# A change to a kernel

A Trainium2 kernel in raw Bass. Each change is traced through the code before it is run; then its result is given, and at the end why.

## The inputs

From the reference program:

~~~python
D_MODEL = 1024
BATCH = 1
SEQ = 128
DEPTH = 1
DEC_BATCH = 1
DEC_SEQ = 512
PAST_LEN = 128
GRID_W = 64
N_HEADS = 6
HEAD_DIM = 64
V_DIM = 2 * HEAD_DIM
ATTN_QK_WIDTH = N_HEADS * 2 * HEAD_DIM
ATTN_V_WIDTH = N_HEADS * V_DIM
N_FOURIER_GROUPS = 4
FOURIER_GROUP_DIM = 64
FOURIER_WIDTH = N_FOURIER_GROUPS * FOURIER_GROUP_DIM
IN_WIDTH = 2 * ATTN_QK_WIDTH + ATTN_V_WIDTH + FOURIER_WIDTH + 2 * D_MODEL
N_EXPERTS = 16
CAPACITY_FACTOR = 2
D_FF = 2816
ROPE_THETA = 10000.0
Q_BLOCK = 128
EPS = 1e-6
SUBLN_EPS = 1e-5
N_MOD = 6
kernel_name = 'hybrid_diffusion_diffattn_fnet_ec'
_drawn_inputs = setup_inputs
def setup_inputs(seed: int = 0) -> dict:
    key = jax.random.key(seed)
    ks = jax.random.split(key, 32)
    f32 = jnp.float32
    nrm = lambda k, shape, s: jax.random.normal(k, shape, f32) * s
    return {
        'x_prompt': nrm(ks[0], (BATCH, SEQ, D_MODEL), 1.0),
        'x_sample': nrm(ks[1], (DEC_BATCH, DEC_SEQ, D_MODEL), 1.0),
        'c': nrm(ks[2], (DEC_BATCH, D_MODEL), 1.0),
        'cache_k': nrm(ks[3], (DEC_BATCH, DEPTH, N_HEADS, PAST_LEN, 2 * HEAD_DIM), 1.0),
        'cache_v': nrm(ks[4], (DEC_BATCH, DEPTH, N_HEADS, PAST_LEN, V_DIM), 1.0),
        'c_ctx': nrm(ks[5], (D_MODEL,), 1.0),
        'w_mod': nrm(ks[6], (DEPTH, D_MODEL, N_MOD * D_MODEL), 0.5 * D_MODEL ** -0.5),
        'b_mod': nrm(ks[7], (DEPTH, N_MOD * D_MODEL), 0.02),
        'g_pre_mix': 1.0 + nrm(ks[8], (DEPTH, D_MODEL), 0.02),
        'g_post_mix': 1.0 + nrm(ks[9], (DEPTH, D_MODEL), 0.02),
        'g_pre_ffn': 1.0 + nrm(ks[10], (DEPTH, D_MODEL), 0.02),
        'g_post_ffn': 1.0 + nrm(ks[11], (DEPTH, D_MODEL), 0.02),
        'w_in': nrm(ks[12], (DEPTH, D_MODEL, IN_WIDTH), D_MODEL ** -0.5),
        'lam_q1': nrm(ks[13], (DEPTH, HEAD_DIM), 0.1),
        'lam_k1': nrm(ks[14], (DEPTH, HEAD_DIM), 0.1),
        'lam_q2': nrm(ks[15], (DEPTH, HEAD_DIM), 0.1),
        'lam_k2': nrm(ks[16], (DEPTH, HEAD_DIM), 0.1),
        'g_subln': 1.0 + nrm(ks[17], (DEPTH, V_DIM), 0.02),
        'w_proj_attn': nrm(ks[18], (DEPTH, ATTN_V_WIDTH, D_MODEL), ATTN_V_WIDTH ** -0.5),
        'w_proj_fourier': nrm(ks[19], (DEPTH, FOURIER_WIDTH, D_MODEL), FOURIER_WIDTH ** -0.5),
        'w_out': nrm(ks[20], (DEPTH, D_MODEL, D_MODEL), D_MODEL ** -0.5),
        'w_router': nrm(ks[21], (DEPTH, D_MODEL, N_EXPERTS), D_MODEL ** -0.5),
        'w_gate': nrm(ks[22], (DEPTH, N_EXPERTS, D_MODEL, D_FF), D_MODEL ** -0.5),
        'w_up': nrm(ks[23], (DEPTH, N_EXPERTS, D_MODEL, D_FF), D_MODEL ** -0.5),
        'w_down': nrm(ks[24], (DEPTH, N_EXPERTS, D_FF, D_MODEL), D_FF ** -0.5),
    }
def setup_inputs(seed=0):
    import zlib
    import numpy as np
    out = dict(_drawn_inputs(seed))
    spreads = {}
    factors = {'g_post_ffn': 8.0, 'lam_k1': 2.902, 'lam_k2': 2.874, 'g_subln': 3.295}
    for name, (base, spread) in spreads.items():
        noise = np.random.default_rng([zlib.crc32(name.encode()), seed]).standard_normal(out[name].shape)
        drawn = base * np.exp(spread * noise) if base else spread * noise
        out[name] = __import__('jax').numpy.asarray(drawn.astype(out[name].dtype))
    for name, factor in factors.items():
        out[name] = (out[name] * factor).astype(out[name].dtype)
    return out
~~~

## The kernel

This version passes the check below. Parts that the changes do not touch are left out, as marked.

~~~python
from contextlib import ExitStack
import math
import numpy as np
import concourse.bass as bass
from concourse import mybir
F32 = mybir.dt.float32
F32R = mybir.dt.float32r
U32 = mybir.dt.uint32
I32 = mybir.dt.int32
ALU = mybir.AluOpType
ACT = mybir.ActivationFunctionType
AXX = mybir.AxisListType.X
P = 128
D = 1024
KD = D // P
LAT = 512
CTX = 128
TOK = LAT + CTX
NT = TOK // P
NL = LAT // P
H = 6
DH = 64
QKV = H * 2 * DH
HALF = QKV // 2
FW = 256
FD = 64
KEYS = P + LAT + CTX
E_ = 16
# ... lines 29 to 32 left out
CL = 2 * LAT // E_
# ... lines 34 to 39 stand in the diff
SUB_EPS = 1e-5
# ... lines 41 to 45 left out
def constants():
    tok = np.arange(LAT)
    half = DH // 4
# ... lines 49 to 52 left out
    rope = np.stack([cos.reshape(LAT, DH), sin.reshape(LAT, DH)], 1)
    def dft(n):
        a = 2 * np.pi * (np.outer(np.arange(n), np.arange(n)) % n) / n
        return np.cos(a), np.sin(a)
    def seq(n):
        c, s = dft(n)
# ... lines 59 to 71 stand in the diff
        def at(name, off, shape, dt=F32):
            return nc.alloc_sbuf_tensor_at(name, shape, dt, offset=SB0 + off)
        def sem(name):
            return ctx.enter_context(nc.semaphore(name))
        ps = ctx.enter_context(nc.psum_tensor("ps", [P, 8, 512], F32))
# ... lines 77 to 80 left out
        d_ring = [at(f"d_ring{i}", D0 + i * 4096, [P, D]) for i in range(DR)]
# ... lines 82 to 89 stand in the diff
        xn = at("xn", 52224, [P, NT, D])
# ... lines 91 to 96 stand in the diff
        dftc = at("dftc", 124928, [P, 2, CTX])
        chan = at("chan", 125952, [P, 256])
        w_pa = at("w_pa", 93184, [P, H, D])
        w_pf = at("w_pf", 117760, [P, 2, D])
        rope = at("rope", 126976, [P, NL, 2, DH])
        zr = [at(f"zr{i}", 129024 + i * 1536, [P, HALF]) for i in range(3)]
        zt = at("zt", 133632, [P, HALF])
# ... lines 104 to 110 left out
        row = [at(f"row{i}", B0 + 8192 + i * 4096, [P, D]) for i in range(2)]
        h2T = [at(f"h2T{i}", B0 + 16384 + i * 4096, [P, KD, P]) for i in range(2)]
        fin = at("fin", 0, [P, NT, D])
# ... lines 114 to 121 stand in the diff
        pr = [at(f"pr{i}", 126976 + i * 2560, [P, TOK]) for i in range(3)] + [at("pr3", M0, [P, TOK])]
        am = [at(f"am{i}", M0 + 2560 * (1 + i), [P, TOK]) for i in range(2)]
        aT = [at(f"aT{i}", M0 + 2560 * (3 + i), [P, TOK]) for i in range(2)]
        on = [at(f"on{i}", M0 + 12800 + 512 * i, [P, P]) for i in range(2)]
# ... lines 126 to 137 left out
        hid = at("hid", E0 + 11776, [CT, 256])
# ... lines 139 to 142 left out
        w_hi = at("w_hi", E0 + 22528, [P, WB, 2, 512], F32R)
        w_lo = at("w_lo", E0 + 22528 + WB * 4096, [P, WB, 2, 512], F32R)
        work = at("work", E0 + 22528, [E_, LAT])
        topv = at("topv", E0 + 24576, [E_, CT])
        topi = at("topi", E0 + 24896, [E_, CT], U32)
        topf = at("topf", E0 + 25216, [E_, CT])
        S0 = [E0 + 53248]
        def small(name, shape, dt=F32):
# ... lines 151 to 160 stand in the diff
        mhalf = small("mhalf", [P, 1])
        gsub = small("gsub", [P, 1])
        ssx, rsx = small("ssx", [P, NT]), small("rsx", [P, NT])
        ssy, rsy = small("ssy", [P, NT]), small("rsy", [P, NT])
        ss2, rs2 = small("ss2", [P, NT]), small("rs2", [P, NT])
        lsum, lexp, nlam = small("lsum", [P, 2]), small("lexp", [P, 2]), small("nlam", [P, 1])
        lneg, lden, lrec = small("lneg", [P, NT]), small("lden", [P, NT]), small("lrec", [P, NT])
        aff = [small(f"aff{i}", [P, E_]) for i in range(2)]
        work_c = small("work_c", [E_, CTX])
        idxT = small("idxT", [CT, E_], I32)
        gT = small("gT", [CT, E_])
        idx_g, idx_s = small("idx_g", [CT, 1], I32), small("idx_s", [CT, 1], I32)
# ... lines 173 to 188 stand in the diff
        t_done, t_ev = sem("t_done"), sem("t_ev")
        nk_stored, nv_stored = sem("nk_stored"), sem("nv_stored")
        g_done, g_ev, fm_done, fm_ev = sem("g_done"), sem("g_ev"), sem("fm_done"), sem("fm_ev")
        s_done, negm_ready, p_ready, a_ready = sem("s_done"), sem("negm_ready"), sem("p_ready"), sem("a_ready")
        aT_done, aT_ev, pv_done, o_sq, on_ready, oT_done, oT_ev = (
            sem(n) for n in ("aT_done", "aT_ev", "pv_done", "o_sq", "on_ready", "oT_done", "oT_ev"))
        mg_done, sig_done, mg_ev = sem("mg_done"), sem("sig_done"), sem("mg_ev")
        gg_done, gg_ev = sem("gg_done"), sem("gg_ev")
        y_done, y_sq, y_used, x1_ready, x1_sq, x2_ready, x2_T = (
            sem(n) for n in ("y_done", "y_sq", "y_used", "x1_ready", "x1_sq", "x2_ready", "x2_T"))
        h2_a, h2_v, lg_done, lneg_ready, lexp_ready, aff_ready, affT_done, affT_used = (
            sem(n) for n in ("h2_a", "h2_v", "lg_done", "lneg_ready", "lexp_ready", "aff_ready", "affT_done", "affT_used"))
        x2_stored = [sem(f"x2_stored{i}") for i in range(2)]
        top_ready, topT_done, idx_ready = sem("top_ready"), sem("topT_done"), sem("idx_ready")
# ... lines 203 to 208 left out
        idxg_set, idxs_set, gathered, scattered = (
            sem(n) for n in ("idxg_set", "idxs_set", "gathered", "scattered"))
        pool_turn = sem("pool_turn")
        xeT_done, xeT_ev, sil_ready, hid_ready, hidT_done, yr_ready = (
            sem(n) for n in ("xeT_done", "xeT_ev", "sil_ready", "hid_ready", "hidT_done", "yr_ready"))
        ld_fin = [sem(f"ld_fin{t}") for t in range(NT)]
        gg2_done, gg2_ev, f_sq, f_ready, out_stored = (
            sem(n) for n in ("gg2_done", "gg2_ev", "f_sq", "f_ready", "out_stored"))
        o_rows = sem("o_rows")
        x_rs, o_rs, y_rs, x1_rs, f_rs = (sem(n) for n in ("x_rs", "o_rs", "y_rs", "x1_rs", "f_rs"))
# ... lines 219 to 240 stand in the diff
        items = [(h, t) for h in range(H) for t in range(NT)]
# ... lines 242 to 252 stand in the diff
                return gu
# ... lines 254 to 279 left out
        def unit_src(unit):
            kind, s, q = unit
            if kind == "d":
                return d_ring[(2 * s + q) % DR][:, :]
# ... lines 284 to 331 stand in the diff
                    c0 = 3 * QKV + FW + g * D + j * 256
                    sp.dma_start(gate_w[j][:, g, :, :],
                                 w_in[:, c0:c0 + 256].rearrange("(k p) n -> p k n", p=P)).then_inc(ld_gate[j], 16)
            sp.wait_ge(mg_done, 8)
            sp.dma_start(wo_sb[:, :, :], w_out.rearrange("(k p) n -> p k n", p=P)).then_inc(ld_wo, 16)
# ... lines 337 to 380 left out
            for t in range(NT):
                sp.wait_ge(f_ready, t + 1)
                dst = y_prompt[0] if t == NL else y_sample[0, t * P:(t + 1) * P]
# ... lines 384 to 388 left out
        def _(pool):
            steps = [0]
            def link(ins):
                steps[0] += 1
                ins.then_inc(p_chain, 1)
                pool.wait_ge(p_chain, steps[0])
            def rstd(out, ss, n, eps):
# ... lines 396 to 401 stand in the diff
                pool.wait_ge(x_sq, i + 1)
                rstd(rsx[:, t:t + 1], ssx[:, t:t + 1], D, EPS).then_inc(x_rs, 1)
            for t in range(NT):
                pool.dma_start(ysum_dram[t * P:(t + 1) * P, :], zero[:, :]).then_inc(scattered, 16)
# ... lines 406 to 461 left out
            pool.wait_ge(scattered, 16 * (NT + E_))
            for t in range(NT):
                pool.wait_ge(f_sq, t + 1)
                rstd(rsx[:, t:t + 1], ssx[:, t:t + 1], D, EPS).then_inc(f_rs, 1)
        @block.tensor
# ... lines 467 to 538 stand in the diff
                    if g >= 3:
                        pe.wait_ge(g_ev, g - 2)
                    mm(ps[:, 4 + g % 3, 0:256], fT[:, c, t * P:(t + 1) * P], chan[:, :], True, True).then_inc(g_done, 1)
                    g += 1
            pe.wait_ge(g_ev, 2 * NT)
            wait_unit(pe, len(UNITS) - 1)
# ... lines 545 to 572 left out
            def trans_a(i):
                h, t = items[i]
                n = 1 if t == NL else 5
                pe.wait_ge(a_ready, i + 1)
                if i >= 1:
# ... lines 578 to 584 stand in the diff
                pe.wait_ge(aT_ev, i + 1)
# ... lines 586 to 588 left out
                for j, s in enumerate(slots):
                    last = mm(ps[:, 6, 0:P], aT[i % 2][:, j * P:(j + 1) * P],
                              vr[:, s, h * P:(h + 1) * P], j == 0, j == len(slots) - 1)
                last.then_inc(pv_done, 1)
            def trans_o(i):
# ... lines 594 to 600 stand in the diff
                if 2 <= i < NITEM + 2:
# ... lines 602 to 608 left out
            for m in range(KD):
                if m % 2 == 0:
                    pe.wait_ge(ld_gate[m // 2], 32)
                cols = slice((m % 2) * P, (m % 2 + 1) * P)
# ... lines 613 to 625 left out
            pe.wait_ge(mg_ev, 2 * KD)
# ... lines 627 to 633 stand in the diff
            def out_proj(i):
                t = TILES[i]
                if i == 0:
                    pe.wait_ge(ld_wo, 16)
# ... lines 638 to 645 left out
            def x2_T_(i):
                pe.wait_ge(x2_ready, i + 1)
                if i >= 1:
                    pe.wait_ge(h2_a, i)
# ... lines 650 to 656 stand in the diff
                    pe.wait_ge(ld_wr, 16)
# ... lines 658 to 664 left out
            def aff_T(i):
                t = TILES[i]
                pe.wait_ge(aff_ready, i + 1)
# ... lines 668 to 674 stand in the diff
                if 1 <= i < NT + 1:
                    x2_T_(i - 1)
                if 2 <= i < NT + 2:
                    router(i - 2)
# ... lines 679 to 686 stand in the diff
                pe.wait_ge(w_hi_ready, unit_no(e, n) + 1)
# ... lines 688 to 703 left out
            def hid_T(e, s):
                pe.wait_ge(hid_ready, val(e, NS, s + 1))
# ... lines 706 to 712 stand in the diff
# ... lines 713 to 718 left out
            def tokens_T(e):
                pe.wait_ge(gathered, val(e, 16, 16))
                if not is_first(e):
# ... lines 722 to 728 stand in the diff
# ... lines 729 to 762 left out
# ... lines 763 to 822 stand in the diff
            for c in range(2):
                act.wait_ge(fm_done, c + 3)
                act.activation(fmT[:, c, LAT:TOK], ps[:, 2 + c, 0:CTX], ACT.Copy).then_inc(fm_ev, 1)
            def exps(i):
                w = CTX if items[i][1] == NL else P + LAT
                for c in range(2):
# ... lines 829 to 833 left out
                    act.activation(pr[n % 4][:, 0:w], ps[:, b:b + 2, :].rearrange("p b n -> p (b n)")[:, 0:w], ACT.Exp,
                                   bias=negm[:, n:n + 1], accum_out=psumr[:, n:n + 1]).then_inc(p_ready, 1)
# ... lines 836 to 991 left out
        def _(dve):
            steps = [0]
            def link(ins):
# ... lines 995 to 1046 stand in the diff
                                  cos, ALU.mult)
# ... lines 1048 to 1052 left out
                for x in range(2):
                    last = dve.tensor_tensor(t5[:, :, :, x, :], b5[:, :, :, 1 - x, :],
# ... lines 1055 to 1066 stand in the diff
                    dve.tensor_copy(Gs[:, t, c, :], ps[:, 4 + g % 3, 0:256]).then_inc(g_ev, 1)
# ... lines 1068 to 1237 left out
            for t in range(NT):
# ... lines 1239 to 1241 left out
                dve.tensor_tensor(fout[:, t, :], fout[:, t, :], x1[:, t, :], ALU.add).then_inc(f_ready, 1)
_INS = ["x_prompt", "x_sample", "c", "cache_k", "cache_v", "c_ctx", "w_mod", "b_mod", "g_pre_mix", "g_post_mix",
# ... lines 1244 to 1246 left out
def kernel(**inputs):
    import concourse.bacc as _bacc
# ... lines 1249 to 1257 stand in the diff
    outs = [nc.dram_tensor(f"out_{i}", s, F32, kind="ExternalOutput").ap() for i, s in enumerate(_OUTS)]
# ... lines 1259 to 1261 left out
~~~

## The check

Each version is built for the chip and then run in the instruction-level simulator with its race detector on. The run must end, and the outputs must be finite and agree with the reference within bounds. A version can fail by a data race, a semaphore race, a deadlock, NaN or inf, wrong values, a read of memory that it has not written, or a refusal by the build. The simulator fills memory that was never written with NaN and refuses most reads of bytes that still belong to an earlier tile.

## Change 1, to the kernel above

~~~diff
--- before.py
+++ after.py
@@ -34,6 +34,7 @@
 CC = 2 * CTX // E_
 CT = CL + CC
 NMOD = 6
+NMB = NMOD * D // 512
 GRID_W = 64
 LAM_INIT = 0.8 - 0.6 * math.exp(-0.3 * 0)
 EPS = 1e-6
@@ -59,13 +60,32 @@
         return np.stack([c, s], 1) / math.sqrt(n * FD)
     c, s = dft(FD)
     chan = np.concatenate([np.kron(np.eye(2), c), np.kron(np.eye(2), -s)], 1)
-    return {"rope": rope, "dftl": seq(LAT), "dftc": seq(CTX), "chan": chan, "eye": np.eye(P)}
+    rope = rope.reshape(NL, P, 2 * DH).transpose(1, 0, 2)
+    return {"rope": rope, "dftl": seq(LAT), "dftc": seq(CTX), "chan": chan}
+def small_columns(i):
+    def col(v):
+        return np.asarray(v, dtype=np.float32).reshape(-1, P).T
+    parts = [np.eye(P, dtype=np.float32)]
+    parts += [col(i[n]) for n in ("b_mod", "g_pre_mix", "g_post_mix", "g_pre_ffn", "g_post_ffn", "c", "c_ctx", "g_subln")]
+    return np.concatenate(parts, 1)
+def lam_rows(i):
+    lam = np.concatenate([np.asarray(i[n])[0] for n in ("lam_q1", "lam_k1", "lam_q2", "lam_k2")])
+    return np.tile(lam, (P, 1))
+def router_blocks(w_router):
+    return np.asarray(w_router)[0].reshape(KD, P, E_).transpose(1, 0, 2).reshape(P, KD * E_)
+def cached_keys(cache_k):
+    return np.asarray(cache_k)[0, 0].transpose(2, 0, 1)
+def cached_values(cache_v):
+    return np.asarray(cache_v)[0, 0].transpose(1, 0, 2).reshape(P, QKV)
 def gate_up_blocks(w_gate, w_up):
     both = np.stack([np.asarray(w_gate)[0], np.asarray(w_up)[0]])
     both = both.reshape(2, E_, 2, KD // 2, P, NS, 256).transpose(1, 5, 2, 4, 3, 0, 6)
     return np.ascontiguousarray(both).reshape(E_, NCH, P, 2048)
+def modulation_blocks(w_mod):
+    blocks = np.asarray(w_mod)[0].reshape(KD, P, NMB, 512).transpose(2, 1, 0, 3)
+    return np.ascontiguousarray(blocks).reshape(NMB, P, KD * 512)
 def program(nc, a, o):
-    w_mod, w_in, w_out = a["w_mod"][0], a["w_in"][0], a["w_out"][0]
+    w_mod, w_in, w_out = a["w_mod_blocks"], a["w_in"][0], a["w_out"][0]
     w_gu, w_down = a["w_gu"], a["w_down"][0]
     y_prompt, y_sample, new_k, new_v = o
     with ExitStack() as ctx:
@@ -82,8 +102,7 @@
         RING = D0 + DR * 4096
         x1 = at("x1", RING, [P, NT, D])
         E0 = RING + NT * D * 4
-        zero = at("zero", 0, [P, D])
-        lamv = at("lamv", 4096, [P, 4, DH])
+        zero = at("zero", 98304, [P, D])
         qT = at("qT", 0, [P, H, TOK])
         kT = at("kT", 15360, [P, H, KEYS])
         vr = at("vr", 33792, [P, 6, QKV])
@@ -91,6 +110,8 @@
         oT = at("oT", 52224, [P, H, TOK])
         fmT = at("fmT", 67584, [P, 2, TOK])
         hT = at("hT", 72704, [P, KD, TOK])
+        mrow1 = [at(f"mrow1_{i}", 46080 + i * 2048, [P, 512]) for i in range(2)]
+        mrow2 = [at(f"mrow2_{i}", 52224 + i * 2048, [P, 512]) for i in range(2)]
         fT = at("fT", 93184, [P, 2, TOK])
         Gs = at("Gs", 98304, [P, NT, 2, 256])
         dftl = at("dftl", 108544, [P, NL, 2, LAT])
@@ -114,8 +135,9 @@
         fout = at("fout", 20480, [P, NT, D])
         ggrow2 = at("ggrow2", 40960, [P, 2, D])
         slab = [at(f"slab{i}", E0 + i * 16384, [P, KD, 512]) for i in range(3)]
-        prow = at("prow", E0 + 49152, [97, P])
-        ck_rows = at("ck_rows", E0 + 49152 + 512, [P, QKV])
+        slab_x = at("slab_x", 0, [P, KD, 512])
+        lamv = at("lamv", E0 + 49152, [P, 4 * DH])
+        sil_w = at("sil_w", E0 + 50176, [P, KD, 32])
         wo_sb = at("wo_sb", E0, [P, KD, D])
         M0 = E0 + 32768
         mT = at("mT", M0, [P, KD, TOK])
@@ -151,10 +173,9 @@
             off = S0[0]
             S0[0] += (int(np.prod(shape[1:])) * 4 + 31) // 32 * 32
             return at(name, off, shape, dt)
-        ident = small("ident", [P, P])
+        par = small("par", [P, 225])
+        ident, pT = par[:, 0:P], par[:, P:P + 97]
         w_r = small("w_r", [P, KD, E_])
-        pT = small("pT", [P, 97])
-        sil_c = small("sil_c", [P, 2, KD])
         modT = small("modT", [P, NMOD * KD, 2])
         A1, A2 = small("A1", [P, 2, KD]), small("A2", [P, 2, KD])
         GG1, GG2 = small("GG1", [P, 2, KD]), small("GG2", [P, 2, KD])
@@ -173,16 +194,18 @@
         assert SB0 + S0[0] <= 229344, S0[0]
         G_PRE_MIX, G_POST_MIX, G_PRE_FFN, G_POST_FFN, C_COL = 48, 56, 64, 72, 80
         SH1, SC1, GT1, SH2, SC2, GT2 = (KD * i for i in range(NMOD))
-        ld_eye, ld_par, ld_lam, ld_tab, ld_cache, ld_dft, ld_wr, ld_wp, ld_wo = (
-            sem(n) for n in ("ld_eye", "ld_par", "ld_lam", "ld_tab", "ld_cache", "ld_dft", "ld_wr", "ld_wp", "ld_wo"))
+        ld_par, ld_lam, ld_tab, ld_cache, ld_dft, ld_wr, ld_wp, ld_wo = (
+            sem(n) for n in ("ld_par", "ld_lam", "ld_tab", "ld_cache", "ld_dft", "ld_wr", "ld_wp", "ld_wo"))
         ld_x = [sem(f"ld_x{t}") for t in range(NT)]
         ld_slab = [sem(f"ld_slab{i}") for i in range(3)]
+        ld_slab_x = sem("ld_slab_x")
         ld_gate = [sem(f"ld_gate{i}") for i in range(4)]
-        par_T, par_ready, silu_ready = sem("par_T"), sem("par_ready"), sem("silu_ready")
+        silu_ready = sem("silu_ready")
         x_sq, xn_ready = sem("x_sq"), sem("xn_ready")
         lam_sum, lam_exp, lam_ready = sem("lam_sum"), sem("lam_exp"), sem("lam_ready")
         zero_set = sem("zero_set")
         xT_lat, xT_ctx = sem("xT_lat"), sem("xT_ctx")
+        sil_zero, mrow_done, mrow_ready, mod_summed = (sem(n) for n in ("sil_zero", "mrow_done", "mrow_ready", "mod_summed"))
         mod_done, mod1_ready, mod2_ready = sem("mod_done"), sem("mod1_ready"), sem("mod2_ready")
         h_even, h_odd = sem("h_even"), sem("h_odd")
         z_done, z_act, z_dve = sem("z_done"), sem("z_act"), sem("z_dve")
@@ -219,22 +242,39 @@
         p_chain = sem("p_chain")
         v_chain = sem("v_chain")
         x_mul, x_add = sem("x_mul"), sem("x_add")
-        MOD1 = [(w_mod, 512 * i, 512) for i in range(4)]
-        MOD2 = [(w_mod, 512 * i, 512) for i in range(4, 12)]
+        N_M1 = 4
         INP = [(w_in, 3 * QKV, FW), (w_in, QKV, HALF), (w_in, QKV + HALF, HALF), (w_in, 0, HALF), (w_in, HALF, HALF),
                (w_in, 2 * QKV, HALF), (w_in, 2 * QKV + HALF, HALF)]
-        SLABS = MOD1 + INP + MOD2
-        N_IN, N_MOD2 = len(MOD1), len(MOD1) + len(INP)
-        UNITS = [("f", N_IN, c, t) for c in range(2) for t in (0, NL)]
+        FLOW = [("mod", i) for i in range(N_M1)]
+        left = list(range(N_M1, NMB))
+        for n, many in enumerate((0, 1, 1, 2, 2, 2, 0)):
+            FLOW += [("in", n)] + [("mod", left.pop(0)) for _ in range(many)]
+        assert not left
+        def slab_no(kind, i):
+            n = FLOW.index((kind, i))
+            return n if n < N_M1 - 1 else n - 1
+        def slab_of(kind, i):
+            return slab_x if (kind, i) == ("mod", N_M1 - 1) else slab[slab_no(kind, i) % 3]
+        UNITS = [("f", 0, c, t) for t in (0, NL) for c in range(2)]
         for n, kind in enumerate("kkqqvv"):
-            UNITS += [(kind, N_IN + 1 + n, n % 2, t) for t in range(NT)]
+            UNITS += [(kind, 1 + n, n % 2, t) for t in range(NT)]
+        def bank(u):
+            return (6, 7, 4, 5)[u] if u < 4 else u % 4
         ev_of, counts = [], {"a": 0, "v": 0}
         for kind, _, _, t in UNITS:
             who = "v" if kind in "qk" and t < NL else "a"
             counts[who] += 1
             ev_of.append((who, counts[who]))
         QK = [u for u, x in enumerate(UNITS) if x[0] in "qk"]
-        NTR = len(QK) + 2
+        MOD_AT, MOD_T_AT = {}, {}
+        behind, slot = 0, 0
+        for kind, i in FLOW[N_M1:]:
+            if kind == "in":
+                behind, slot = max(u for u, x in enumerate(UNITS) if x[1] == i), 0
+            else:
+                MOD_AT[behind + slot] = [i]
+                MOD_T_AT[behind + slot + 1] = [i]
+                slot += 1
         def wait_unit(eng, u):
             who, n = ev_of[u]
             eng.wait_ge(z_act if who == "a" else z_dve, n)
@@ -242,11 +282,11 @@
         TILES = [NL] + list(range(NL))
         def cond(t):
             return 1 if t == NL else 0
-        def slab_multiplied(eng, n):
-            if N_IN <= n < N_MOD2:
-                eng.wait_ge(z_done, max(u for u, x in enumerate(UNITS) if x[1] == n) + 1)
+        def slab_multiplied(eng, kind, i):
+            if kind == "in":
+                eng.wait_ge(z_done, max(u for u, x in enumerate(UNITS) if x[1] == i) + 1)
             else:
-                eng.wait_ge(mod_done, n + 1 if n < N_IN else n + 1 - len(INP))
+                eng.wait_ge(mrow_done, i + 1)
         def step_units(s):
             gu = [("gu", s, q) for q in range(KD // 2)]
             if s == 0:
@@ -284,48 +324,53 @@
             return gu_ring[:, (2 * s + q // 2) % GUR, q % 2, :]
         def unit_dst(buf, slot):
             return buf[:, slot, :, :].rearrange("p a n -> p (a n)")
-        def loaded(eng, n):
-            eng.wait_ge(ld_slab[n % 3], 16 * (n // 3 + 1))
+        def loaded(eng, kind, i):
+            if (kind, i) == ("mod", N_M1 - 1):
+                eng.wait_ge(ld_slab_x, 16)
+            else:
+                n = slab_no(kind, i)
+                eng.wait_ge(ld_slab[n % 3], 16 * (n // 3 + 1))
         block = ctx.enter_context(nc.Block())
         @block.sync
         def _(sp):
-            sp.dma_start(ident[:, :], a["eye"]).then_inc(ld_eye, 16)
+            sp.dma_start(par[:, :], a["small"]).then_inc(ld_par, 16)
             for t in TILES:
                 src = a["x_prompt"][0] if t == NL else a["x_sample"][0, t * P:(t + 1) * P]
                 sp.dma_start(x1[:, t, :], src).then_inc(ld_x[t], 16)
-            par = [(a["b_mod"], 0, 48), (a["g_pre_mix"], 48, 8), (a["g_post_mix"], 56, 8), (a["g_pre_ffn"], 64, 8),
-                   (a["g_post_ffn"], 72, 8), (a["c"], 80, 8)]
-            for v, r, n in par:
-                sp.dma_start(prow[r:r + n, :], v.rearrange("o (k p) -> (o k) p", p=P)).then_inc(ld_par, 16)
-            sp.dma_start(prow[88:96, :], a["c_ctx"].rearrange("(k p) -> k p", p=P)).then_inc(ld_par, 16)
-            sp.dma_start(prow[96:97, :], a["g_subln"]).then_inc(ld_par, 16)
-            def load_slab(n):
-                w, c0, cols = SLABS[n]
+            def load_slab(kind, i):
+                if (kind, i) == ("mod", N_M1 - 1):
+                    sp.dma_start(slab_x[:, :, :].rearrange("p k n -> p (k n)"), w_mod[i]).then_inc(ld_slab_x, 16)
+                    return
+                n = slab_no(kind, i)
                 if n >= 3:
-                    slab_multiplied(sp, n - 3)
-                sp.dma_start(slab[n % 3][:, :, 0:cols],
-                             w[:, c0:c0 + cols].rearrange("(k p) n -> p k n", p=P)).then_inc(ld_slab[n % 3], 16)
-            for n in range(3):
-                load_slab(n)
-            for i, name in enumerate(("lam_q1", "lam_k1", "lam_q2", "lam_k2")):
-                sp.dma_start(lamv[:, i, :], a[name].to_broadcast([P, DH])).then_inc(ld_lam, 16)
-            sp.dma_start(rope[:, :, :, :], a["rope"].rearrange("(t p) c d -> p t c d", p=P)).then_inc(ld_tab, 16)
-            sp.dma_start(w_r[:, :, :], a["w_router"][0].rearrange("(k p) e -> p k e", p=P)).then_inc(ld_wr, 16)
-            sp.dma_start(ck_rows[:, :].rearrange("p (h d) -> p h d", h=H),
-                         a["cache_k"][0, 0].rearrange("h s d -> s h d")).then_inc(ld_cache, 16)
-            sp.dma_start(vr[:, 0, :].rearrange("p (h d) -> p h d", h=H),
-                         a["cache_v"][0, 0].rearrange("h s d -> s h d")).then_inc(ld_cache, 16)
+                    slab_multiplied(sp, *next(x for x in FLOW if x != ("mod", N_M1 - 1) and slab_no(*x) == n - 3))
+                if kind == "mod":
+                    sp.dma_start(slab[n % 3][:, :, :].rearrange("p k n -> p (k n)"), w_mod[i]).then_inc(ld_slab[n % 3], 16)
+                else:
+                    w, c0, cols = INP[i]
+                    sp.dma_start(slab[n % 3][:, :, 0:cols],
+                                 w[:, c0:c0 + cols].rearrange("(k p) n -> p k n", p=P)).then_inc(ld_slab[n % 3], 16)
+            for x in FLOW[:N_M1]:
+                load_slab(*x)
+            sp.dma_start(rope[:, :, :, :].rearrange("p t c d -> p t (c d)"), a["rope"]).then_inc(ld_tab, 16)
+            sp.dma_start(lamv[:, :], a["lam"]).then_inc(ld_lam, 16)
+            for x in FLOW[N_M1:N_M1 + 3]:
+                load_slab(*x)
+            slab_multiplied(sp, "mod", N_M1 - 1)
+            sp.dma_start(kT[:, :, 0:P], a["ck"]).then_inc(ld_cache, 16)
+            sp.dma_start(vr[:, 0, :], a["cv"]).then_inc(ld_cache, 16)
+            sp.dma_start(w_r[:, :, :].rearrange("p k e -> p (k e)"), a["w_r"]).then_inc(ld_wr, 16)
             sp.dma_start(dftl[:, :, :, :], a["dftl"].rearrange("(t p) c n -> p t c n", p=P)).then_inc(ld_dft, 16)
             sp.dma_start(dftc[:, :, :], a["dftc"]).then_inc(ld_dft, 16)
             sp.dma_start(chan[:, :], a["chan"]).then_inc(ld_dft, 16)
-            for n in range(3, len(SLABS)):
-                load_slab(n)
+            for x in FLOW[N_M1 + 3:]:
+                load_slab(*x)
             sp.wait_ge(fm_done, 4)
             sp.dma_start(w_pa[:, :, :], a["w_proj_attn"][0].rearrange("(h p) n -> p h n", p=P)).then_inc(ld_wp, 16)
             sp.dma_start(w_pf[:, :, :], a["w_proj_fourier"][0].rearrange("(h p) n -> p h n", p=P)).then_inc(ld_wp, 16)
             for j in range(4):
                 if j == 0:
-                    slab_multiplied(sp, len(SLABS) - 1)
+                    slab_multiplied(sp, *FLOW[-1])
                 if j == 1:
                     sp.wait_ge(pv_done, NITEM)
                 for g in range(2):
@@ -396,6 +441,7 @@
                 link(pool.tensor_scalar(out, ss, 1.0 / n, eps, ALU.mult, ALU.add))
                 return pool.tensor_tensor(out, out, mhalf[:, :], ALU.pow)
             pool.memset(mhalf[:, :], -0.5).then_inc(zero_set, 1)
+            pool.memset(sil_w[:, :, :], 0.0).then_inc(sil_zero, 1)
             pool.memset(zero[:, :], 0.0).then_inc(zero_set, 1)
             pool.wait_ge(zero_set, 2)
             for i, t in enumerate(TILES):
@@ -467,72 +513,104 @@
         def _(pe):
             def mm(out, lhsT, rhs, first, last, **kw):
                 return pe.matmul(out, lhsT, rhs, start=first, stop=last, **kw)
-            pe.wait_ge(ld_eye, 16)
-            pe.wait_ge(ld_par, 16 * 8)
-            pe.transpose(ps[:, 7, 384:384 + 97], prow[:, :], ident[0:97, 0:97]).then_inc(par_T, 1)
             def x_lat(k):
                 for t in range(NL):
-                    last = pe.transpose(ps[:, k % 4, t * P:(t + 1) * P], xn[:, t, k * P:(k + 1) * P], ident[:, :])
+                    last = pe.transpose(ps[:, k % 4, t * P:(t + 1) * P], xn[:, t, k * P:(k + 1) * P], ident)
                 last.then_inc(xT_lat, 1)
             pe.wait_ge(xn_ready, NT)
             for k in range(4):
                 x_lat(k)
+            def mod_rows(i):
+                loaded(pe, "mod", i)
+                if i >= 2:
+                    pe.wait_ge(mrow_ready, i - 1)
+                if i >= N_M1 + 2:
+                    pe.wait_ge(mod_summed, i - 1)
+                for k0 in range(0, KD, 4):
+                    for j in range(4):
+                        last = mm(ps[32 * j:32 * j + 32, 6 + i % 2, :], sil_w[:, k0 + j, :], slab_of("mod", i)[:, k0 + j, :],
+                                  k0 == 0, k0 > 0)
+                last.then_inc(mrow_done, 1)
+            def mod_T(i):
+                mrow = (mrow1 if i < N_M1 else mrow2)[i % 2]
+                pe.wait_ge(mrow_ready, i + 1)
+                if 2 <= i < N_M1:
+                    pe.wait_ge(mod_summed, i - 1)
+                for m in range(4):
+                    last = pe.transpose(ps[:, (4 if i < N_M1 else 6) + i % 2, m * P:(m + 1) * P],
+                                        mrow[:, m * P:(m + 1) * P], ident)
+                last.then_inc(mod_done, 1)
+            pe.wait_ge(silu_ready, 1)
+            for i in range(N_M1):
+                mod_rows(i)
+                if i >= 1:
+                    mod_T(i - 1)
+            mod_T(N_M1 - 1)
+            pe.wait_ge(mod_summed, N_M1)
             for k in range(KD):
                 last = pe.transpose(ps[:, 4 + k // 4, (k % 4) * P:(k % 4 + 1) * P], xn[:, NL, k * P:(k + 1) * P],
-                                    ident[:, :])
+                                    ident)
             last.then_inc(xT_ctx, 1)
-            def modulation(n, m0):
-                loaded(pe, n)
-                for m in range(4):
-                    for k in range(KD):
-                        c = 256 + 2 * (m0 + m)
-                        last = mm(ps[:, 7, c:c + 2], slab[n % 3][:, k, m * P:(m + 1) * P], sil_c[:, :, k],
-                                  k == 0, k == KD - 1)
-                last.then_inc(mod_done, 1)
-            pe.wait_ge(silu_ready, 1)
-            for n in range(4):
-                modulation(n, 4 * n)
+            def h_part(k):
+                pe.wait_ge(h_even if k % 2 == 0 else h_odd, k // 2 + 1)
+            def f_part(c, k, c0, c1):
+                return mm(ps[:, bank(c if c0 == 0 else 2 + c), 0:c1 - c0], slab_of("in", 0)[:, k, c * P:(c + 1) * P],
+                          hT[:, k, c0:c1], k == 0, k == KD - 1)
+            loaded(pe, "in", 0)
+            for k in range(4):
+                h_part(k)
+                f_part(0, k, 0, LAT)
             for k in range(4, KD):
-                pe.wait_ge(h_even if k % 2 == 0 else h_odd, (k - 4) // 2 + 2)
                 x_lat(k)
+            for k in range(4):
+                f_part(1, k, 0, LAT)
+            for k in range(4, KD):
+                h_part(k)
+                last = f_part(0, k, 0, LAT)
+            last.then_inc(z_done, 1)
+            for k in range(4, KD):
+                last = f_part(1, k, 0, LAT)
+            last.then_inc(z_done, 1)
             pe.wait_ge(h_even, KD // 2 + 1)
             pe.wait_ge(h_odd, KD // 2 + 1)
+            for c in range(2):
+                for k in range(KD):
+                    last = f_part(c, k, LAT, TOK)
+                last.then_inc(z_done, 1)
             def transposes(j):
                 b = ps[:, 4 + j % 2, 0:HALF]
                 if j >= 2:
                     pe.wait_ge(t_ev, j - 1)
-                if j < len(QK):
-                    wait_unit(pe, QK[j])
-                    src = zr[j % 3][:, :]
                 else:
-                    pe.wait_ge(ld_cache, 32)
-                    src = ck_rows[:, (j - len(QK)) * HALF:(j - len(QK) + 1) * HALF]
+                    wait_unit(pe, 2 + j)
+                wait_unit(pe, QK[j])
+                src = zr[j % 3][:, :]
                 for h in range(3):
-                    last = pe.transpose(b[:, h * P:(h + 1) * P], src[:, h * P:(h + 1) * P], ident[:, :])
+                    last = pe.transpose(b[:, h * P:(h + 1) * P], src[:, h * P:(h + 1) * P], ident)
                 last.then_inc(t_done, 1)
             for u, (kind, n, half, t) in enumerate(UNITS):
-                if u == 0 or UNITS[u - 1][1] != n:
-                    loaded(pe, n)
-                if u >= 4:
+                if u < 4:
+                    continue
+                if UNITS[u - 1][1] != n:
+                    loaded(pe, "in", n)
+                if u >= 8:
                     wait_unit(pe, u - 4)
                 for k in range(KD):
-                    if kind == "f":
-                        c0, c1 = (0, LAT) if t < NL else (LAT, TOK)
-                        last = mm(ps[:, u % 4, 0:c1 - c0], slab[n % 3][:, k, half * P:(half + 1) * P],
-                                  hT[:, k, c0:c1], k == 0, k == KD - 1)
-                    else:
-                        last = mm(ps[:, u % 4, 0:HALF], hT[:, k, t * P:(t + 1) * P], slab[n % 3][:, k, 0:HALF],
-                                  k == 0, k == KD - 1)
+                    last = mm(ps[:, bank(u), 0:HALF], hT[:, k, t * P:(t + 1) * P], slab_of("in", n)[:, k, 0:HALF],
+                              k == 0, k == KD - 1)
                 last.then_inc(z_done, 1)
                 if u - 1 in QK:
                     transposes(QK.index(u - 1))
-            for j in range(len(QK), NTR):
-                transposes(j)
-            for i in range(8):
-                modulation(N_MOD2 + i, 16 + 4 * i)
+                for i in MOD_T_AT.get(u, ()):
+                    mod_T(i)
+                for i in MOD_AT.get(u, ()):
+                    if i == N_M1:
+                        wait_unit(pe, 1)
+                    mod_rows(i)
+            pe.wait_ge(ld_cache, 32)
             pe.wait_ge(ld_dft, 48)
             wait_unit(pe, 3)
-            pe.wait_ge(t_ev, NTR)
+            pe.wait_ge(mod_summed, NMB)
             g = 0
             for t in range(NT):
                 for c in range(2):
@@ -578,7 +656,7 @@
                     pe.wait_ge(aT_ev, i)
                 for j in range(n):
                     dst = ps[:, 4, j * P:(j + 1) * P] if j < 4 else ps[:, 5, 0:P]
-                    last = pe.transpose(dst, am[i % 2][:, j * P:(j + 1) * P], ident[:, :])
+                    last = pe.transpose(dst, am[i % 2][:, j * P:(j + 1) * P], ident)
                 last.then_inc(aT_done, 1)
             def pv(i):
                 h, t = items[i]
@@ -594,7 +672,7 @@
                 pe.wait_ge(on_ready, i + 1)
                 if i >= 1:
                     pe.wait_ge(oT_ev, i)
-                pe.transpose(ps[:, 7, 0:P], on[i % 2][:, :], ident[:, :]).then_inc(oT_done, 1)
+                pe.transpose(ps[:, 7, 0:P], on[i % 2][:, :], ident).then_inc(oT_done, 1)
             for i in range(NITEM + 5):
                 if i < NITEM:
                     scores(i)
@@ -627,7 +705,7 @@
             for c in range(2):
                 for k in range(KD):
                     last = pe.transpose(ps[:, 2 * c + k // 4, (k % 4) * P:(k % 4 + 1) * P],
-                                        GG1[:, c, k:k + 1].to_broadcast([P, P]), ident[:, :])
+                                        GG1[:, c, k:k + 1].to_broadcast([P, P]), ident)
                     if k == 0 and c == 0:
                         last.then_inc(mixer_gone, 1)
             last.then_inc(gg_done, 1)
@@ -650,7 +728,7 @@
                     pe.wait_ge(h2_v, i)
                 for k in range(KD):
                     last = pe.transpose(ps[:, 4 + k // 4, (k % 4) * P:(k % 4 + 1) * P],
-                                        row[i % 2][:, k * P:(k + 1) * P], ident[:, :])
+                                        row[i % 2][:, k * P:(k + 1) * P], ident)
                 last.then_inc(x2_T, 1)
             def router(i):
                 if i == 0:
@@ -668,7 +746,7 @@
                 if i == 1:
                     pe.wait_ge(affT_used, 1)
                 dst = ps[0:E_, 7, 0:P] if t == NL else ps[0:E_, 7, t * P:(t + 1) * P]
-                pe.transpose(dst, aff[i % 2][:, :], ident[:, :]).then_inc(affT_done, 1)
+                pe.transpose(dst, aff[i % 2][:, :], ident).then_inc(affT_done, 1)
             for i in range(NT + 3):
                 if i < NT:
                     out_proj(i)
@@ -679,8 +757,8 @@
                 if i >= 3:
                     aff_T(i - 3)
             pe.wait_ge(top_ready, 1)
-            pe.transpose(ps[0:CT, 5, 0:E_], topf[:, :], ident[0:E_, 0:E_])
-            pe.transpose(ps[0:CT, 5, E_:2 * E_], topv[:, :], ident[0:E_, 0:E_]).then_inc(topT_done, 1)
+            pe.transpose(ps[0:CT, 5, 0:E_], topf[:, :], par[0:E_, 0:E_])
+            pe.transpose(ps[0:CT, 5, E_:2 * E_], topv[:, :], par[0:E_, 0:E_]).then_inc(topT_done, 1)
             pe.wait_ge(idx_ready, 1)
             def split_product(e, n, out, lhs, first, last_):
                 slot = unit_slot(e, n)
@@ -706,7 +784,7 @@
                 if s >= 1 or not is_first(e):
                     pe.wait_ge(hT_lo_ready, val(e, NS, s))
                 for f in range(2):
-                    last = pe.transpose(ps[:, 7, f * CT:(f + 1) * CT], hid[:, f * P:(f + 1) * P], ident[0:CT, 0:CT])
+                    last = pe.transpose(ps[:, 7, f * CT:(f + 1) * CT], hid[:, f * P:(f + 1) * P], par[0:CT, 0:CT])
                 last.then_inc(hidT_done, 1)
             def down(e, s, f, at_):
                 if f == 0:
@@ -722,7 +800,7 @@
                     pe.wait_ge(x_mul, val(e, 2, 0))
                 for k in range(KD):
                     last = pe.transpose(ps[:, 3 + k // 4, (k % 4) * CT:(k % 4 + 1) * CT], xe[:, k * P:(k + 1) * P],
-                                        ident[0:CT, 0:CT])
+                                        par[0:CT, 0:CT])
                 last.then_inc(xeT_done, 1)
             def before(e):
                 return (e[0], e[1] - 1)
@@ -763,60 +841,64 @@
             for c in range(2):
                 for k in range(KD):
                     last = pe.transpose(ps[:, 2 * c + k // 4, (k % 4) * P:(k % 4 + 1) * P],
-                                        GG2[:, c, k:k + 1].to_broadcast([P, P]), ident[:, :])
+                                        GG2[:, c, k:k + 1].to_broadcast([P, P]), ident)
             last.then_inc(gg2_done, 1)
         @block.scalar
         def _(act):
+            act.wait_ge(ld_par, 16)
+            act.wait_ge(sil_zero, 1)
+            act.activation(sil_w[:, :, 0:2].rearrange("p k c -> p c k"),
+                           pT[:, C_COL:C_COL + 16].rearrange("p (c k) -> p c k", c=2), ACT.Silu).then_inc(silu_ready, 1)
             for t in TILES:
                 act.wait_ge(ld_x[t], 16)
                 act.activation(xn[:, t, :], x1[:, t, :], ACT.Square, accum_out=ssx[:, t:t + 1]).then_inc(x_sq, 1)
-            act.wait_ge(par_ready, 1)
-            act.activation(sil_c[:, :, :], pT[:, C_COL:C_COL + 16].rearrange("p (c k) -> p c k", c=2),
-                           ACT.Silu).then_inc(silu_ready, 1)
-            act.wait_ge(lam_sum, 2)
-            act.activation(lexp[:, :], lsum[:, :], ACT.Exp).then_inc(lam_exp, 1)
+            def mod_copy(i):
+                act.wait_ge(mrow_done, i + 1)
+                if i >= 2:
+                    act.wait_ge(mod_done, i - 1)
+                mrow = (mrow1 if i < N_M1 else mrow2)[i % 2]
+                act.activation(mrow[:, :], ps[:, 6 + i % 2, :], ACT.Copy).then_inc(mrow_ready, 1)
+            for i in range(N_M1):
+                mod_copy(i)
             act.wait_ge(mod1_ready, 1)
+            for k in range(1, KD, 2):
+                act.wait_ge(xT_lat, k + 1)
+                act.activation(hT[:, k, 0:LAT], ps[:, k % 4, :], ACT.Identity, bias=modT[:, SH1 + k, 0:1],
+                               scale=A1[:, 0, k:k + 1]).then_inc(h_odd, 1)
             act.wait_ge(xT_ctx, 1)
             for k in range(4, KD):
                 last = act.activation(hT[:, k, LAT:TOK], ps[:, 4 + k // 4, (k % 4) * P:(k % 4 + 1) * P], ACT.Identity,
                                       bias=modT[:, SH1 + k, 1:2], scale=A1[:, 1, k:k + 1])
             last.then_inc(h_odd, 1)
-            for k in range(1, KD, 2):
-                act.wait_ge(xT_lat, k + 1)
-                act.activation(hT[:, k, 0:LAT], ps[:, k % 4, :], ACT.Identity, bias=modT[:, SH1 + k, 0:1],
-                               scale=A1[:, 0, k:k + 1]).then_inc(h_odd, 1)
+            act.wait_ge(lam_sum, 2)
+            act.activation(lexp[:, :], lsum[:, :], ACT.Exp).then_inc(lam_exp, 1)
             def t_copy(j):
                 act.wait_ge(t_done, j + 1)
                 b = ps[:, 4 + j % 2, 0:HALF].rearrange("p (h t) -> p h t", h=3)
-                if j >= len(QK):
-                    h0 = 3 * (j - len(QK))
-                    act.activation(kT[:, h0:h0 + 3, 0:P], b, ACT.Copy).then_inc(t_ev, 1)
-                    return
                 kind, _, half, t = UNITS[QK[j]]
                 h0 = 3 * half
                 if kind == "q":
                     act.activation(qT[:, h0:h0 + 3, t * P:(t + 1) * P], b, ACT.Copy, scale=DH ** -0.5).then_inc(t_ev, 1)
                 else:
                     act.activation(kT[:, h0:h0 + 3, P + t * P:2 * P + t * P], b, ACT.Copy).then_inc(t_ev, 1)
-            act.wait_ge(scattered, 16 * NT)
             for u, (kind, n, half, t) in enumerate(UNITS):
                 if kind == "f" or kind == "v" or t == NL:
                     act.wait_ge(z_done, u + 1)
                 if kind == "f":
                     c0, c1 = (0, LAT) if t < NL else (LAT, TOK)
-                    act.activation(fT[:, half, c0:c1], ps[:, u % 4, 0:c1 - c0], ACT.Copy).then_inc(z_act, 1)
+                    act.activation(fT[:, half, c0:c1], ps[:, bank(u), 0:c1 - c0], ACT.Copy).then_inc(z_act, 1)
                 elif kind == "v":
-                    act.activation(vr[:, t + 1, half * HALF:(half + 1) * HALF], ps[:, u % 4, 0:HALF],
+                    act.activation(vr[:, t + 1, half * HALF:(half + 1) * HALF], ps[:, bank(u), 0:HALF],
                                    ACT.Copy).then_inc(z_act, 1)
                 elif t == NL:
                     j = QK.index(u)
                     if j >= 3:
                         act.wait_ge(t_done, j - 2)
-                    act.activation(zr[j % 3][:, :], ps[:, u % 4, 0:HALF], ACT.Copy).then_inc(z_act, 1)
+                    act.activation(zr[j % 3][:, :], ps[:, bank(u), 0:HALF], ACT.Copy).then_inc(z_act, 1)
                 if u - 1 in QK:
                     t_copy(QK.index(u - 1))
-            for j in range(len(QK), NTR):
-                t_copy(j)
+                for i in MOD_AT.get(u, ()):
+                    mod_copy(i)
             for c in range(2):
                 act.wait_ge(fm_done, c + 1)
                 act.activation(fmT[:, c, 0:LAT], ps[:, c, :], ACT.Copy).then_inc(fm_ev, 1)
@@ -995,52 +1077,54 @@
                 steps[0] += 1
                 ins.then_inc(v_chain, 1)
                 dve.wait_ge(v_chain, steps[0])
-            dve.wait_ge(par_T, 1)
-            dve.tensor_copy(pT[:, :], ps[:, 7, 384:384 + 97]).then_inc(par_ready, 1)
             for t in TILES:
                 dve.wait_ge(x_rs, TILES.index(t) + 1)
                 dve.tensor_scalar(xn[:, t, :], x1[:, t, :], rsx[:, t:t + 1], None, ALU.mult).then_inc(xn_ready, 1)
-            dve.wait_ge(par_ready, 1)
-            dve.tensor_scalar(gsub[:, :], pT[:, 96:97], 1.0 - LAM_INIT, None, ALU.mult)
-            dve.wait_ge(ld_lam, 64)
-            for i in range(2):
-                dve.tensor_tensor_reduce(zt[:, DH * i:DH * (i + 1)], lamv[:, 2 * i, :], lamv[:, 2 * i + 1, :], 1.0, 0.0,
-                                         ALU.mult, ALU.add, lsum[:, i:i + 1]).then_inc(lam_sum, 1)
-            dve.wait_ge(lam_exp, 1)
-            dve.tensor_scalar(nlam[:, :], lexp[:, 1:2], lexp[:, 0:1], LAM_INIT, ALU.subtract, ALU.subtract)
             def gain(out, col, gcol, plus):
                 for c in range(2):
                     last = dve.scalar_tensor_tensor(out[:, c, :], modT[:, col:col + KD, c], plus,
                                                     pT[:, gcol:gcol + KD], ALU.add, ALU.mult)
                 return last
-            def mod_copy(m0, m1):
-                return dve.tensor_tensor(modT[:, m0:m1, :],
-                                         ps[:, 7, 256 + 2 * m0:256 + 2 * m1].rearrange("p (m c) -> p m c", c=2),
+            def mod_sum(i):
+                dve.wait_ge(mod_done, i + 1)
+                parts = ps[:, (4 if i < N_M1 else 6) + i % 2, :].rearrange("p (m j x) -> p m x j", m=4, j=4)
+                dve.tensor_reduce(modT[:, 4 * i:4 * i + 4, :], parts[:, :, 0:2, :], AXX, ALU.add).then_inc(mod_summed, 1)
+            def mod_bias(m0, m1):
+                return dve.tensor_tensor(modT[:, m0:m1, :], modT[:, m0:m1, :],
                                          pT[:, m0:m1].unsqueeze(2).to_broadcast([P, m1 - m0, 2]), ALU.add)
-            dve.wait_ge(mod_done, 4)
-            link(mod_copy(0, 2 * KD))
+            for i in range(N_M1):
+                mod_sum(i)
+            dve.wait_ge(mod_summed, N_M1)
+            link(mod_bias(0, 2 * KD))
             gain(A1, SC1, G_PRE_MIX, 1.0).then_inc(mod1_ready, 1)
             dve.wait_ge(mod1_ready, 1)
+            for k in range(0, KD, 2):
+                dve.wait_ge(xT_lat, k + 1)
+                dve.tensor_scalar(hT[:, k, 0:LAT], ps[:, k % 4, :], A1[:, 0, k:k + 1], modT[:, SH1 + k, 0:1],
+                                  ALU.mult, ALU.add).then_inc(h_even, 1)
             dve.wait_ge(xT_ctx, 1)
             for k in range(4):
                 last = dve.tensor_scalar(hT[:, k, LAT:TOK], ps[:, 4 + k // 4, (k % 4) * P:(k % 4 + 1) * P],
                                          A1[:, 1, k:k + 1], modT[:, SH1 + k, 1:2], ALU.mult, ALU.add)
             last.then_inc(h_even, 1)
-            for k in range(0, KD, 2):
-                dve.wait_ge(xT_lat, k + 1)
-                dve.tensor_scalar(hT[:, k, 0:LAT], ps[:, k % 4, :], A1[:, 0, k:k + 1], modT[:, SH1 + k, 0:1],
-                                  ALU.mult, ALU.add).then_inc(h_even, 1)
+            dve.wait_ge(ld_par, 16)
+            dve.tensor_scalar(gsub[:, :], pT[:, 96:97], 1.0 - LAM_INIT, None, ALU.mult)
+            dve.wait_ge(ld_lam, 16)
+            for i in range(2):
+                dve.tensor_tensor_reduce(zt[:, DH * i:DH * (i + 1)], lamv[:, 2 * i * DH:(2 * i + 1) * DH],
+                                         lamv[:, (2 * i + 1) * DH:(2 * i + 2) * DH], 1.0, 0.0,
+                                         ALU.mult, ALU.add, lsum[:, i:i + 1]).then_inc(lam_sum, 1)
+            dve.wait_ge(lam_exp, 1)
+            dve.tensor_scalar(nlam[:, :], lexp[:, 1:2], lexp[:, 0:1], LAM_INIT, ALU.subtract, ALU.subtract)
             dve.wait_ge(ld_tab, 16)
-            for j, u in enumerate(QK):
+            def rotate(j, u):
                 kind, n, half, t = UNITS[u]
-                if t == NL:
-                    continue
                 dve.wait_ge(z_done, u + 1)
                 if j >= 3:
                     dve.wait_ge(t_done, j - 2)
                     if UNITS[QK[j - 3]][0] == "k" and UNITS[QK[j - 3]][3] == NL:
                         dve.wait_ge(nk_stored, 16 * ((j - 3) // NT + 1))
-                b = ps[:, u % 4, 0:HALF]
+                b = ps[:, bank(u), 0:HALF]
                 z = zr[j % 3]
                 cos = rope[:, t, 0, :].unsqueeze(1).to_broadcast([P, 6, DH])
                 dve.tensor_tensor(z[:, :].rearrange("p (g d) -> p g d", d=DH), b.rearrange("p (g d) -> p g d", d=DH),
@@ -1055,12 +1139,18 @@
                                              s4[:, :, x, :].unsqueeze(1).to_broadcast([P, 6, 2, DH // 4]), ALU.mult)
                 link(last)
                 dve.tensor_tensor(z[:, :], z[:, :], zt[:, :], ALU.add).then_inc(z_dve, 1)
-            dve.wait_ge(mod_done, 12)
-            link(mod_copy(2 * KD, NMOD * KD))
+            for u, (kind, n, half, t) in enumerate(UNITS):
+                if u in QK and t < NL:
+                    rotate(QK.index(u), u)
+                for i in MOD_T_AT.get(u, ()):
+                    mod_sum(i)
+            dve.wait_ge(mod_summed, NMB)
+            link(mod_bias(2 * KD, NMOD * KD))
             gain(A2, SC2, G_PRE_FFN, 1.0)
             gain(GG1, GT1, G_POST_MIX, 0.0)
             gain(GG2, GT2, G_POST_FFN, 0.0).then_inc(mod2_ready, 1)
             g = 0
+            dve.wait_ge(scattered, 16 * NT)
             for t in range(NT):
                 for c in range(2):
                     dve.wait_ge(g_done, g + 1)
@@ -1249,9 +1339,17 @@
     from concourse.bass_utils import run_bass_kernel_spmd as _run
     nc = _bacc.Bacc("TRN2", target_bir_lowering=False, num_devices=1)
     arrays, aps = {}, {}
-    given = {n: np.ascontiguousarray(inputs[n]) for n in _INS if n not in ("w_gate", "w_up")}
+    given = {n: np.ascontiguousarray(inputs[n]) for n in _INS if n in ("x_prompt", "x_sample", "w_in", "w_proj_attn",
+                                                                       "w_proj_fourier", "w_out", "w_down")}
+    given["small"] = small_columns(inputs)
+    given["lam"] = lam_rows(inputs)
+    given["w_r"] = router_blocks(inputs["w_router"])
+    given["ck"] = cached_keys(inputs["cache_k"])
+    given["cv"] = cached_values(inputs["cache_v"])
+    given["w_mod_blocks"] = modulation_blocks(inputs["w_mod"])
     given["w_gu"] = gate_up_blocks(inputs["w_gate"], inputs["w_up"])
     given.update({n: np.ascontiguousarray(v, dtype=np.float32) for n, v in constants().items()})
+    given = {n: np.ascontiguousarray(v, dtype=np.float32) for n, v in given.items()}
     for name, v in given.items():
         arrays[f"in_{name}"] = v
         aps[name] = nc.dram_tensor(f"in_{name}", v.shape, F32, kind="ExternalInput").ap()
~~~

### Trace

1. The hunks in order.
 - NMB = 12; host packers for `small`, `lam`, `w_r`, `ck`, `cv`, `w_mod_blocks`; rope relaid.
 - `zero` moves to 98304. New: `mrow1` 46080, `mrow2` 52224, `slab_x` 0, `sil_w` E0+50176; `lamv` moves to E0+49152. `par` replaces `ident` and `pT`.
 - Semaphores `sil_zero`, `mrow_done`, `mrow_ready`, `mod_summed`, `ld_slab_x`; FLOW, UNITS, `bank(u)`, MOD_AT and MOD_T_AT.
 - Sync: packed loads, and the cached keys straight into kT.
 - GpSimd: memset of `sil_w`. TensorE: `mod_rows` (banks 6, 7), `mod_T` (4, 5, then 6, 7), f units split up.
 - ScalarE: `mod_copy`, and the `scattered` wait gone. VectorE: `mod_sum`, `mod_bias`, `rotate`, and the `scattered` wait added.
 - Host: fewer inputs given.

2. Shapes of packed inputs. `small` is 128 + 48 + 4*8 + 8 + 8 + 1 = 225 columns, which is `par`. C_COL = 80 and g_subln at 96 agree. `lam` is [128, 256] in order q1, k1, q2, k2, and the slices 2i and 2i+1 pair them rightly. `ck` is [d, h, s] into `kT[:, :, 0:P]`, the layout the removed transposes made. `cv` is [s, h*d]. `w_mod_blocks[n, p, k*512+c]` is w[k*128+p, n*512+c]. Rope is [P, NL, 128]. All fit.

3. Small space. `par` takes 928 bytes; `ident` plus `pT` took 512 + 416 = 928, and `sil_c` goes. The area shrinks by 64 bytes.

4. Does anything read `par` before it lands? ScalarE waits `ld_par` before its Silu and squares. TensorE's first transpose waits `xn_ready` 5, reached through `x_rs`, `x_sq` and that ScalarE queue. VectorE's `mod_bias` and `gain` come before its own `ld_par` wait, but after `x_rs`, on the same chain.

5. `sil_w`: GpSimd zeroes all 32 columns, ScalarE waits `sil_zero` and writes columns 0:2, and TensorE waits `silu_ready`. The bytes end at E0+51200, below E0+53248, and above the slabs' end at E0+49152.

6. Arithmetic of a modulation block. Group j puts k = j (start) and k = 4+j (stop) into partitions 32j..32j+31. Could one start clear another group's bits? The Trainium skill's PSUM page gives the cleared region as bank × written quadrants, so the four groups are independent. Output starts 0, 32, 64, 96 are legal column tiles. All 128 partitions of the bank are written, columns 2..31 of each group being zeros, so the full-bank copy reads no unwritten bytes. After transposition, column m*128 + 32j + x holds part j of column x; `"p (m j x) -> p m x j"` sliced 0:2 and reduced over j gives [P, 4, 2], the shape of `modT[:, 4i:4i+4, :]`.

7. First four blocks by hand. TensorE's order: rows 0, rows 1, T0, rows 2, T1, rows 3, T2, T3. Rows 2 waits `mrow_ready` 1 before reusing bank 6. T2 waits `mod_summed` 1 before reusing bank 4. Copy 2 waits `mod_done` 1 before reusing `mrow1[0]`. No cycle appears; T0 precedes rows 2. TensorE then waits `mod_summed` 4 before xT_ctx uses banks 4 and 5.

8. The f units. f_part c uses banks 6, 7; the sums waited on follow the copies that emptied those banks. `h_part(0..3)` waits h_even 2 and h_odd 2, so x_lat 4..7 reuse drained banks 0..3. ScalarE and VectorE now do all latent copies before the context ones: counts 1..4 are latent, 5 is context. h_part(7) needs h_odd 4, and both 5s are awaited before context parts enter banks 4, 5. UNITS order (lat c0, lat c1, ctx c0, ctx c1) matches the z_done order. Since xT_ctx is issued earlier, no queue waits for ever.

9. FLOW: mod0-3, in0, in1, m4, in2, m5, in3, m6, m7, in4, m8, m9, in5, m10, m11, in6. Slab numbers: in0 = 3, in1 = 4, m4 = 5, through in6 = 17. MOD_AT: 8:m4, 13:m5, 18:m6, 19:m7, 23:m8, 24:m9, 28:m10, 29:m11; each T is one unit later.
 Does consuming u19 (in4) before m7 deadlock Sync? in4 is slab 11 and waits slab 8 = in3, z_done 19; m7 is slab 10 and already loaded. m9 waits m7's rows at u19; in5 waits z_done 24; m11 waits `mrow_done` 10 from u24; in6 waits z_done 29. Each precedes its need.

10. Middle trip u = 18, 19. m6 waits mrow_ready 5 and mod_summed 5, the latter from VectorE after u9. u19: T6 waits copy 6, made by ScalarE at u18; rows 7 then wait mod_summed 6, from u14. ScalarE's copy 7 at u19 waits mrow_done 8, issued there. VectorE's sum 6 follows rotate(19), which needs from other engines only z_done 20 and t_done 13. Last trip: rows 11 at u29 wait sum 9 (VectorE u25), T11 at u30. It advances. m4 in bank 6 also has `wait_unit(pe, 1)` for both f units in 6 and 7.

11. Transposes: j = 0, 1 use banks 4, 5 after `wait_unit(2 + j)`; later ones wait t_ev j-1. The removed `t_ev` NTR wait is a suspicion for g-stage banks 4 and 5. ScalarE's last t_copy(19) stands at u24; TensorE at u33 waits unit 29 from the same FIFO ScalarE queue, so bank 5 is drained. Bank 6 is covered by `mod_summed` NMB.

12. Overlays. `slab_x` (0..16384) covers qT and 1024 bytes of kT: the `ck` load waits mrow_done 4, and ScalarE's qT and kT copies follow TensorE work issued after rows 3. `mrow1` lies on vr slots 4 and 5, written only by the v units. `mrow2` lies on xn tile 0; its first writer waits mrow_done 5, after every x_lat. oT comes later still.

13. `zero` now shares bytes with Gs (98304..108544); fT ends at 98304. VectorE waits `scattered` 80 before the first Gs copy, so dropping ScalarE's wait over qT is answered. `w_pa` covers it only after fm_done 4.

14. lam: `zt` from the reductions is followed by a lam_exp wait before rotate writes `zt`. ScalarE reaches lexp after hT work that needs nothing from VectorE's lam part. gate 0 waits z_done 34, after all rows and all slabs. Addresses of `gate_w` and the new_k stores are left out.

15. Nothing found fails. The riskiest new access is the shared use of banks 6 and 7 by f units, rows and transposes; `if i == N_M1: wait_unit(pe, 1)` and `pe.wait_ge(mod_summed, i - 1)` close it. Remaining doubt is over builder acceptance of the 32-row fp32 matmul outputs and the unseen lines. The forecast is a pass.

Verdict before the run: it passes the check (chance of passing: 80 in 100).

### Result

The version passed the check.

## Why change 1 passed

A near version read memory that it had not written, or went out of bounds:

~~~text
RuntimeError: Attempt to read data for sbuf tensor par_146 (id: 103) accessed memory that's potentially conflicting with
  - mT_106 (line 92, 
~~~

From that version to this one (the hunks that bear on the fault; 6 others are left out):

~~~diff
--- before.py
+++ after.py
@@ -136,4 +137,6 @@
         slab = [at(f"slab{i}", E0 + i * 16384, [P, KD, 512]) for i in range(3)]
         slab_x = at("slab_x", 0, [P, KD, 512])
+        lamv = at("lamv", E0 + 49152, [P, 4 * DH])
+        sil_w = at("sil_w", E0 + 50176, [P, KD, 32])
         wo_sb = at("wo_sb", E0, [P, KD, D])
         M0 = E0 + 32768
@@ -166,12 +169,11 @@
         topi = at("topi", E0 + 24896, [E_, CT], U32)
         topf = at("topf", E0 + 25216, [E_, CT])
-        S0 = [E0 + 50688]
+        S0 = [E0 + 53248]
         def small(name, shape, dt=F32):
             off = S0[0]
             S0[0] += (int(np.prod(shape[1:])) * 4 + 31) // 32 * 32
             return at(name, off, shape, dt)
-        par = small("par", [P, 484])
-        ident, pT, lamv = par[:, 0:P], par[:, P:P + 97], par[:, P + 100:P + 356]
-        sil_w = small("sil_w", [P, KD, 32])
+        par = small("par", [P, 225])
+        ident, pT = par[:, 0:P], par[:, P:P + 97]
         w_r = small("w_r", [P, KD, E_])
         modT = small("modT", [P, NMOD * KD, 2])
~~~

What could most easily break is the placement of long-lived `par` beside `mT`. From the code, `mT` starts at `M0 = E0 + 32768` and takes 8*640*4 = 20480 bytes, ending at E0+53248. `S0 = [E0 + 53248]` starts the small area exactly there, so `par` stays outside.

The near version had `S0 = [E0 + 50688]` and a 484-column `par`: 1936 bytes, E0+50688 to E0+52624, wholly inside `mT`. The message names that pair, a read of `par` against `mT`. The reading instruction is not named; likely it is a transpose with `ident` after `mT` is written, such as those of `GG1` behind `pe.wait_ge(mg_ev, 2 * KD)`.

The passing version still lays `lamv` (E0+49152 to E0+50176) and `sil_w` (to E0+51200) under `mT`, but both are dead by then. `lamv` is last read in the two reductions before `lam_exp`, and `sil_w` by `mod_rows(11)` at unit 29. The gate matmuls wait `ld_gate`, and its first load follows `slab_multiplied(sp, *FLOW[-1])`, z_done 34. The writers of `mT` are left out.

The rule comes from the check: the simulator refuses most reads of bytes that still belong to an earlier tile, and the message reports the bytes of `par` as potentially conflicting with `mT`. On a chip (not run), `mT` values would replace the identity.

The trace in hindsight. The forecast was right. The trace missed the decisive overlay, though: step 3 counts only the change in the small area's size, step 5 bounds `sil_w` by the slabs and E0+53248, and step 12 omits `lamv` and `sil_w` under `mT`. Step 14's z_done 34 bears on that lifetime, but the trace does not connect it to `mT`. Steps 6 to 11 carry the bank, slab and semaphore counts, which recount correctly. The result settles for the checker step 15's doubts about the 32-row fp32 outputs and the lines left out; step 14 also named `gate_w` and the new_k stores as left out.

To carry over. When buffers at fixed addresses are packed or moved, compare each one's byte range and last read with every later tensor over those bytes; only data dead before the later write may lie there, and an identity matrix used to the end may not.
